# A change to a kernel

A Trainium2 kernel in Tile for eight cores. Each change is traced through the code before it is run; then its result is given, and at the end why.

## The inputs

From the reference program:

~~~python
D_MODEL = 1024
BATCH = 1
SEQ = 512
DEPTH = 2
CTX_LEN = 256
GRID_W = 64
D_MIX = D_MODEL
CONV_CH = D_MIX // 2
RET_HEADS = 4
RET_DK = (D_MIX - CONV_CH) // RET_HEADS
RET_DV = RET_DK
RET_W = RET_HEADS * RET_DV
N_PROJ = 3 * CONV_CH + 4 * RET_W
CHUNK = 128
ROPE_BASE = 10000.0
PEER_HEADS = 8
N_KEYS = 128
N_EXPERTS = N_KEYS * N_KEYS
PEER_TOPK = 16
PEER_DK = 256
PEER_HALF = PEER_DK // 2
PEER_BLOCK = 128
ALPHA = float((2 * DEPTH) ** 0.25)
BETA = float((8 * DEPTH) ** -0.25)
LN_EPS = 1e-5
GN_EPS = 1e-5
kernel_name = 'hybrid_conv_retention_peer_dit'
_drawn_inputs = setup_float32
def setup_float32(seed: int = 0) -> dict:
    key = jax.random.key(0)
    ks = jax.random.split(key, 17)
    n = jax.random.normal
    f32 = jnp.float32
    col_scale = jnp.concatenate([
        jnp.ones((2 * CONV_CH,), f32), jnp.full((CONV_CH,), BETA, f32),
        jnp.ones((2 * RET_W,), f32), jnp.full((RET_W,), BETA, f32),
        jnp.ones((RET_W,), f32)])
    return {
        'x': n(ks[0], (BATCH, SEQ, D_MODEL), f32),
        'c': n(ks[1], (BATCH, D_MODEL), f32),
        'ctx': n(ks[2], (BATCH, CTX_LEN, D_MODEL), f32),
        'c_ctx': n(ks[3], (D_MODEL,), f32),
        'w_mod': n(ks[4], (DEPTH, D_MODEL, 6 * D_MODEL), f32) * D_MODEL ** -0.5,
        'b_mod': 0.02 * n(ks[5], (DEPTH, 6 * D_MODEL), f32),
        'w_in': n(ks[6], (DEPTH, D_MODEL, N_PROJ), f32) * (D_MODEL ** -0.5) * col_scale,
        'conv_w': n(ks[7], (DEPTH, CONV_CH, 3), f32) * 3 ** -0.5,
        'w_out': n(ks[8], (DEPTH, D_MIX, D_MODEL), f32) * (D_MIX ** -0.5) * BETA,
        'ln1_g': 1.0 + 0.02 * n(ks[9], (DEPTH, D_MODEL), f32),
        'ln1_b': 0.02 * n(ks[10], (DEPTH, D_MODEL), f32),
        'peer_wq': n(ks[11], (DEPTH, D_MODEL, PEER_HEADS * PEER_DK), f32) * D_MODEL ** -0.5,
        'peer_keys': n(ks[12], (DEPTH, 2, N_KEYS, PEER_HALF), f32) * PEER_HALF ** -0.5,
        'peer_u': n(ks[13], (DEPTH, N_EXPERTS, D_MODEL), f32) * D_MODEL ** -0.5,
        'peer_v': n(ks[14], (DEPTH, N_EXPERTS, D_MODEL), f32) * BETA,
        'ln2_g': 1.0 + 0.02 * n(ks[15], (DEPTH, D_MODEL), f32),
        'ln2_b': 0.02 * n(ks[16], (DEPTH, D_MODEL), f32),
    }
def setup_float32(seed=0):
    import zlib
    import numpy as np
    out = dict(_drawn_inputs(seed))
    spreads = {}
    factors = {}
    for name, (base, spread) in spreads.items():
        noise = np.random.default_rng([zlib.crc32(name.encode()), seed]).standard_normal(out[name].shape)
        drawn = base * np.exp(spread * noise) if base else spread * noise
        out[name] = jnp.asarray(drawn.astype(out[name].dtype))
    for name, factor in factors.items():
        out[name] = (out[name] * factor).astype(out[name].dtype)
    return out
def setup_inputs():
    return {k: jnp.asarray(v).astype(jnp.bfloat16) for k, v in setup_float32(0).items()}
~~~

## The kernel

This version passes the check below. Parts that the changes do not touch are left out, as marked.

~~~python
import numpy as np
import ml_dtypes
import concourse.bass as bass
from concourse import mybir
from concourse.kernels.custom_comms import mesh
F32 = mybir.dt.float32
BF = mybir.dt.bfloat16
FH = mybir.dt.float16
I32 = mybir.dt.int32
A = mybir.AluOpType
ACT = mybir.ActivationFunctionType
AX = mybir.AxisListType
GROUPS = [list(range(8))]
DEPTH = 2
ALPHA = float((2 * DEPTH) ** 0.25)
EPS = 1e-5
KEEP7 = -128
KEEP8 = -256
TB = 8
def input_shard_spec():
    ax = ("core_a", "core_b", "hbm")
    return {
        "peer_wq": (None, None, ax),
        "peer_u": (None, ax, None),
        "peer_v": (None, ax, None),
    }
def _lat_pos(R, i):
    return (R % 2) * 256 + (R // 2) * 64 + i
def _ctx_pos(R, i):
    return (R % 2) * 128 + (R // 2) * 32 + i
def _tables():
# ... lines 32 to 35 left out
    for m in range(128):
        if m % 64 < 32:
            rm[m + 32, m] = -1.0
        else:
            rm[m - 32, m] = 1.0
    t["rmat"] = rm.astype(np.float16)
# ... lines 42 to 45 left out
    def cs(pos):
        base = np.where(d[:, None] < 64, pos[None, :] // 64, pos[None, :] % 64)
        ang = base * inv[d % 32][:, None]
        return np.stack([np.cos(ang), np.sin(ang)], 1).astype(np.float16)
    t["csk"] = cs(latk)
# ... lines 51 to 55 left out
    for c in range(8):
# ... lines 57 to 60 left out
        def self_decay(s, qq):
            df = qq[None, :] - s[:, None]
            return np.where(df >= 0, np.exp(np.maximum(df, 0) * lf), np.exp(np.maximum(-df, 0) * lb))
        def ctx_decay(l, qq):
            return np.exp((qq[None, :] + 256 - l[:, None]) * lf) + np.exp((512 - qq[None, :] + l[:, None]) * lb)
        for j in range(4):
            blk = self_decay(latk[j * 128:(j + 1) * 128], q)
# ... lines 68 to 76 left out
    t["d1"] = (d1 * scale).astype(bf)
    t["iota7"] = np.broadcast_to(np.tile(np.arange(128, dtype=np.int32), 2)[None], (128, 256)).copy()
    code = [(0, c) for c in range(16)] + [(r, 0) for r in range(1, 16)]
    code += [(1, c) for c in range(1, 8)]
    code += [(r, c) for r in (2, 3) for c in range(1, 5)]
    code += [(r, c) for r in (4, 5, 6, 7) for c in range(1, 3)]
    t["code"] = np.broadcast_to(np.array([r * 16 + c for r, c in code], np.int32)[None], (128, 54)).copy()
    t["io16"] = np.broadcast_to(np.tile(np.arange(16), 16)[None], (128, 256)).astype(bf)
    t["ioT"] = np.broadcast_to(np.repeat(np.arange(128), TB)[None], (128, 128 * TB)).astype(bf)
    return t
def kernel(tc, ins, outs):
    nc = tc.nc
    pid = nc.partition_id()
    hb = pid % 2
    hp = pid // 2
    V, S, G, T = nc.vector, nc.scalar, nc.gpsimd, nc.tensor
    tab = {k: nc.inline_tensor(v, name="tab_" + k) for k, v in _tables().items()}
    with tc.sbuf_pool(name="keep", bufs=1) as keep, tc.psum_pool(name="ps", bufs=1) as psp:
        def mm(shape, dt=F32):
            return psp.tile(shape, dt, tag="mm", bufs=4, name="mm")
        def tpp(shape, dt=BF):
            return psp.tile(shape, dt, tag="tp", bufs=2, name="tp")
        def aux(shape, dt=F32):
            return psp.tile(shape, dt, tag="aux", bufs=2, name="aux")
        def const(nm, shape, dt, src=None, eng=None):
            t = keep.tile(shape, dt, name="c_" + nm)
            (eng or nc.sync).dma_start(out=t[:], in_=tab[nm][:] if src is None else src)
            return t
        def allgather(o, i, split=False):
            if not split:
                mesh.tile_mesh_allgather_device(tc, o, i, "R p c f -> S p c R f", replica_groups=GROUPS)
                return
            oh = [o[:, 4 * k:4 * k + 4] for k in range(2)]
            with tc.collective(replica_groups=GROUPS, shared_outs=oh, sems=2) as cc:
                incs = [cc.remote_dma_broadcast_einops(oh[k], i[:, 4 * k:4 * k + 4], remote_sem=cc.sems[k], repeat="R p c f -> S p c R f") for k in range(2)]
                for k in range(2):
                    cc.wait_inc(cc.sems[k], incs[k], acquire=[oh[k]])
        pc = keep.tile([16, 128], BF, name="pc")
        nc.scalar.dma_start(out=pc[0:8, :], in_=ins["c"][0, :].rearrange("(a p) -> a p", p=128))
        nc.scalar.dma_start(out=pc[8:16, :], in_=ins["c_ctx"][:].rearrange("(a p) -> a p", p=128))
        ident = const("ident", [128, 128], BF, eng=nc.scalar)
        prow = keep.tile([96, 128], BF, name="prow")
        ones_d = keep.tile([128, 128], BF, name="ones_d")
        V.memset(ones_d[:], 1.0 / 1024)
        epst = keep.tile([128, 1], F32, name="epst")
        V.memset(epst[:], EPS)
        epst4 = keep.tile([128, 1], F32, name="epst4")
        V.memset(epst4[:], 4 * EPS)
        mix = keep.tile([128, 4, 2, 2, 96], BF, name="mix")
        G.memset(mix[:], 0.0)
        identh = keep.tile([128, 128], FH, name="identh")
        V.tensor_copy(identh[:], ident[:])
        pv = keep.tile([128, 96], F32, name="pv")
        pv2 = keep.tile([128, 64], F32, name="pv2")
        sc = keep.tile([128, 8, 2], BF, name="sc")
        xa = [keep.tile([128, 8, 32], F32, name=f"xa{g}") for g in range(3)]
        agb = keep.tile([128, 4, 16], F32, name="agb")
        wbuf = keep.tile([128, 512], BF, name="wbuf")
        G.memset(wbuf[:], 1.0)
        mparts = {}
        coef = {}
        ut = [None] * 16
        vt = [None] * 16
        cw = {}
        Mt = [None, None]
        def warm_pe(n):
            ps = mm([128, 512])
            for _ in range(n):
                T.matmul(ps[:], ident[:], wbuf[:], start=True, stop=True)
        def mod_load(l, pool, lo, w, nm, tag, split=2):
            wm = pool.tile([128, 8, w], BF, name=nm, tag=tag)
            wv = ins["w_mod"][l, :, bass.ds(pid * w + lo, w)].rearrange("(c p) n -> p c n", p=128)
            n = 8 // split
            for k in range(split):
                nc.sync.dma_start(out=wm[:, n * k:n * k + n, :], in_=wv[:, n * k:n * k + n, :])
            return wm
        def mod_finish(l, wm, nk, part0, nm):
            ps = aux([128, nk, 2])
            for k in range(nk):
                for c in range(8):
                    T.matmul(ps[:, k, :], wm[:, c, k * 128:(k + 1) * 128], sc[:, c, :], start=c == 0, stop=c == 7)
            own = keep.tile([128, nk * 2], F32, name="mown" + nm)
            V.tensor_copy(own[:], ps[:].rearrange("p a b -> p (a b)"))
            raw = keep.tile([128, 8, nk * 2], F32, name="mraw" + nm)
            mesh.tile_mesh_allgather_device(tc, raw[:], own[:], "R p f -> S p R f", replica_groups=GROUPS)
            def add():
                mt = keep.tile([128, 8 * nk, 2], F32, name="mt" + nm)
                o = 48 * l + 8 * part0
                V.tensor_tensor(
                    mt[:], raw[:].rearrange("p r (a b) -> p (r a) b", b=2),
                    pv[:, o:o + 8 * nk].unsqueeze(2).to_broadcast([128, 8 * nk, 2]), op=A.add)
                for k in range(nk):
                    mparts[l, part0 + k] = mt[:, 8 * k:8 * k + 8, :]
            return add
        def lnp(idx, l):
            return pv2[:, 16 * idx + 8 * l:16 * idx + 8 * l + 8]
        def affine(nm, gidx, l, ms, ml):
            s1 = keep.tile([128, 8, 2], F32, name="afs", tag="afs", bufs=2)
            G.tensor_scalar_add(s1[:], mparts[ml, ms + 1], 1.0)
            g = keep.tile([128, 8, 2], F32, name="afg", tag="afg", bufs=2)
            G.tensor_tensor(g[:], s1[:], lnp(gidx, l).unsqueeze(2).to_broadcast([128, 8, 2]), op=A.mult)
            bb = keep.tile([128, 8, 2], F32, name="afb", tag="afb", bufs=2)
            G.tensor_tensor(bb[:], s1[:], lnp(gidx + 1, l).unsqueeze(2).to_broadcast([128, 8, 2]), op=A.mult)
            b2 = keep.tile([128, 8, 2], F32, name="afb2", tag="afb2", bufs=2)
            G.tensor_tensor(b2[:], bb[:], mparts[ml, ms], op=A.add)
            for sfx, src in (("g", g), ("b", b2)):
                for k in range(2):
                    t = keep.tile([128, 8, 32], FH, name=f"co_{nm}{sfx}{k}", tag=f"co_{nm}{sfx}{k}")
                    G.tensor_copy(t[:], src[:, :, k:k + 1].to_broadcast([128, 8, 32]))
                    coef[nm + sfx, k] = t
        def layer_norm_steps(l, which, g, ysrc, pool, hnm, res, fast=False):
            kind = 1 if g == 2 else 0
            m = mparts[l, 2 if which == 0 else 5][:, :, kind]
            z = pool.tile([128, 8, 32], F32, name="z", tag="z", bufs=3)
            zz = pool.tile([128, 8, 2, 32], BF, name="zz", tag="zz", bufs=3)
            o = 0
            for k in range(2):
                y = ysrc[k]() if callable(ysrc[k]) else ysrc[k]
                n = y.shape[1]
                sl = slice(o, o + n)
                o += n
                V.tensor_tensor(z[:, sl, :], y, m[:, sl].unsqueeze(2).to_broadcast([128, n, 32]), op=A.mult)
                V.tensor_tensor(z[:, sl, :], z[:, sl, :], xa[g][:, sl, :], op=A.add)
                S.activation(zz[:, sl, 1, :], z[:, sl, :], ACT.Square)
                V.tensor_copy(zz[:, sl, 0, :], z[:, sl, :])
                yield
            st = aux([128, 2, 32])
            for c in range(8):
                T.matmul(st[:].rearrange("p a n -> p (a n)"), ones_d[:], zz[:, c, :, :].rearrange("p a n -> p (a n)"), start=c == 0, stop=c == 7)
            musq = pool.tile([128, 32], F32, name="musq", tag="musq", bufs=2)
            S.activation(musq[:], st[:, 0, :], ACT.Square)
            V.tensor_tensor(z[:], z[:], st[:, 0, :].unsqueeze(1).to_broadcast([128, 8, 32]), op=A.subtract)
            var = pool.tile([128, 32], F32, name="var", tag="var", bufs=2)
            V.tensor_tensor(var[:], st[:, 1, :], musq[:], op=A.subtract)
            rstd = pool.tile([128, 32], F32, name="rstd", tag="rstd", bufs=2)
            S.activation(rstd[:], var[:], ACT.Sqrt, bias=epst[:])
            if hnm is None:
                V.tensor_tensor(z[:], z[:], lnp(2, l).unsqueeze(2).to_broadcast([128, 8, 32]), op=A.mult)
                V.reciprocal(rstd[:], rstd[:])
                V.tensor_tensor(z[:], z[:], rstd[:].unsqueeze(1).to_broadcast([128, 8, 32]), op=A.mult)
                t = pool.tile([128, 8, 32], BF, name="xb", tag="h", bufs=2)
                for k in range(2):
                    V.tensor_tensor(t[:, 4 * k:4 * k + 4], z[:, 4 * k:4 * k + 4], lnp(3, l)[:, 4 * k:4 * k + 4].unsqueeze(2).to_broadcast([128, 4, 32]), op=A.add)
                res["t"] = t
                yield
                return
            t = pool.tile([128, 8, 32], FH, name="t", tag="t", bufs=3)
            h = pool.tile([128, 8, 32], FH, name="h", tag="h", bufs=2)
            res["t"], res["h"] = t, h
            rb = rstd[:].unsqueeze(1).to_broadcast([128, 8, 32])
            if fast:
                zg = pool.tile([128, 8, 32], F32, name="zg", tag="zg")
                V.tensor_tensor(zg[:], z[:], coef[hnm + "g", kind][:], op=A.mult)
                yield
                V.reciprocal(rstd[:], rstd[:])
                V.tensor_tensor(h[:], zg[:], rb, op=A.mult)
            else:
                yield
                V.reciprocal(rstd[:], rstd[:])
                V.tensor_tensor(t[:], z[:], rb, op=A.mult)
                V.tensor_tensor(h[:], t[:], coef[hnm + "g", kind][:], op=A.mult)
            res["last"] = V.tensor_tensor(h[:], h[:], coef[hnm + "b", kind][:], op=A.add)
            if fast:
                V.tensor_tensor(t[:], z[:], rb, op=A.mult)
            yield
        def residual(l, which, g, t, eng=None):
            k = 2 * which
            ga = agb[:, k, 8 * l:8 * l + 8].unsqueeze(2).to_broadcast([128, 8, 32])
            ba = agb[:, k + 1, 8 * l:8 * l + 8].unsqueeze(2).to_broadcast([128, 8, 32])
            e = eng or G
            e.tensor_tensor(xa[g][:], t[:], ga, op=A.mult)
            e.tensor_tensor(xa[g][:], xa[g][:], ba, op=A.add)
        us = {}
        SPIN0 = 12
        def load_spin(l, i):
            src = ins["peer_u"][l, i * 128:(i + 1) * 128, :].rearrange("(j b) (c q a) -> q b c j a", j=4, q=4, a=32)
            for q in range(4):
                nc.sync.dma_start(out=us[i][32 * q:32 * q + 32].rearrange("p (c j a) -> p c j a", c=8, j=4), in_=src[q])
        def load_u(l, idx):
            for i in idx:
                us[i] = keep.tile([128, 1024], BF, name=f"us{i}", tag=f"vt{i}")[:]
                if l == 0 and i >= SPIN0:
                    load_spin(l, i)
                    continue
                for k in range(4):
                    nc.sync.dma_start(out=us[i][:, 256 * k:256 * k + 256], in_=ins["peer_u"][l, i * 128:(i + 1) * 128, 256 * k:256 * k + 256])
        def load_u_work(l, pool, tag, bufs, i0):
            t = pool.tile([128, 4, 1024], BF, name="usw", tag=tag, bufs=bufs)
            for i in range(4):
                us[i0 + i] = t[:, i]
                load_spin(l, i0 + i)
        def spin_u(i):
            ut[i] = keep.tile([128, 8, 128], BF, name=f"ut{i}", tag=f"ut{i}")
            V.transpose(ut[i][:].rearrange("p c e -> p (c e)"), us[i])
        def turn_u(idx, eng=None):
            for i in idx:
                ut[i] = keep.tile([128, 8, 128], BF, name=f"ut{i}", tag=f"ut{i}")
                ps = tpp([128, 8, 128])
                for c in range(8):
                    T.transpose(ps[:, c, :], us[i][:, c * 128:(c + 1) * 128], ident[:])
                (eng or (V.tensor_copy if i % 2 else S.copy))(ut[i][:], ps[:])
        def load_v(l, idx=range(16)):
            for i in idx:
                vt[i] = keep.tile([128, 1024], BF, name=f"vt{i}", tag=f"vt{i}")
                for k in range(4):
                    nc.sync.dma_start(out=vt[i][:, 256 * k:256 * k + 256], in_=ins["peer_v"][l, i * 128:(i + 1) * 128, 256 * k:256 * k + 256])
        def fold_load(l, pool, tag, bufs):
            wq = []
            for k in range(2):
                t = pool.tile([128, 4, 256], BF, name="wq", tag=tag, bufs=bufs)
                for e in range(2):
                    nc.sync.dma_start(out=t[:, 2 * e:2 * e + 2], in_=ins["peer_wq"][l, 512 * k + 256 * e:512 * k + 256 * e + 256, :].rearrange("(c p) n -> p c n", p=128))
                wq.append(t)
            ky = pool.tile([128, 2, 128], BF, name="ky", tag="ky")
            nc.sync.dma_start(out=ky[:], in_=ins["peer_keys"][l, :, :, :].rearrange("a n j -> n a j"))
            return wq, ky
        def fold_steps(l, pool, loaded, tag, bufs, ps_, eng):
            wq, ky = loaded
            kps = tpp([128, 2, 128])
            for a in range(2):
                T.transpose(kps[:, a, :], ky[:, a, :], ident[:])
            kT = pool.tile([128, 2, 128], BF, name="kyT", tag="kyT")
            S.copy(kT[:], kps[:])
            wqT = []
            for a in range(2):
                ps = tpp([128, 8, 128])
                for c in range(8):
                    T.transpose(ps[:, c, :], wq[c // 4][:, c % 4, a * 128:(a + 1) * 128], ident[:])
                t = pool.tile([128, 8, 128], BF, name="wqT", tag=tag, bufs=bufs)
                (S.copy if a or l else V.tensor_copy)(t[:], ps[:])
                wqT.append(t)
            yield
            m = keep.tile([128, 8, 256], FH, name="Mt", tag="Mt")
            for c2 in range(4):
                ps = ps_([128, 2, 2, 128])
                for ci in range(2):
                    for a in range(2):
                        T.matmul(ps[:, ci, a, :], wqT[a][:, 2 * c2 + ci, :], kT[:, a, :], start=True, stop=True)
                eng[c2](m[:, 2 * c2:2 * c2 + 2, :], ps[:].rearrange("p c a n -> p c (a n)"))
            Mt[l] = m
            yield
        def win_one(l, W, k):
            wv = ins["w_in"][l, :, :].rearrange("(c p) (s h j) -> p c s h j", p=128, s=7, h=4)
            for e in range(2):
                nc.sync.dma_start(out=W[k][:, 4 * e:4 * e + 4], in_=wv[:, 4 * e:4 * e + 4, k, bass.ds(hp, 1), :].rearrange("p c o j -> p c (o j)"))
        def load_win(l, pool, order):
            if l == 0:
                W = [pool.tile([128, 8, 128], BF, name=f"win{k}", tag=f"win{k}")[:] for k in range(7)]
            else:
                wt = pool.tile([128, 7, 8, 128], BF, name="winx", tag="wx")
                W = [wt[:, k] for k in range(7)]
            for k in order:
                win_one(l, W, k)
            return W
        def load_wout(l, pool, tag, bufs):
            wv = ins["w_out"][l, :, :].rearrange("(c p) n -> p c n", p=128)
            wo = []
            for k in range(2):
                t = pool.tile([128, 4, 1024], BF, name="wo", tag=tag, bufs=bufs)
                for q in range(4):
                    for e in range(2):
                        nc.sync.dma_start(out=t[:, q, 512 * e:512 * e + 512], in_=wv[:, 4 * k + q, 512 * e:512 * e + 512])
                wo.append(t)
            return wo
        def conv_weights(l):
            t = keep.tile([128, 3], BF, name=f"cwb{l}")
            nc.sync.dma_start(out=t[:], in_=ins["conv_w"][l, bass.ds(hp * 128, 128), :])
            f = keep.tile([128, 3], F32, name=f"cwf{l}")
            V.tensor_copy(f[:], t[:])
            cw[l] = f
        def mixer(l, pool, W, wo, hg, hctx, hcw, dt_, tg):
            with_ctx = hcw is not None
            nq = 384 if with_ctx else 256
            nb = nq // 128
            def qcols(g, c):
                return hg[g][:, c].rearrange("p (q b) f -> p q b f", b=2)[:, :, bass.ds(hb, 1), :].rearrange("p q o f -> p q (o f)")
            def kcols(g, c):
                return hg[g][:, c].rearrange("p r f -> p (r f)")
            def qproj(ps, s, cwide, ctx=with_ctx):
                for g in range(2):
                    o = ps[:, g * 128:(g + 1) * 128].rearrange("p (q f) -> p q f", f=32)
                    for c in range(8):
                        T.matmul(o, W[s][:, c, :], qcols(g, c), start=c == 0, stop=c == 7)
                if ctx:
                    n = 130 if cwide else 128
                    for c in range(8):
                        T.matmul(ps[:, 256:256 + n], W[s][:, c, :], hcw(c) if cwide else hcw(c)[:, 1:129], start=c == 0, stop=c == 7)
            kT = pool.tile([128, 768], FH, name="kT")
            qT = pool.tile([128, nq], FH, name="qT")
            vT = pool.tile([128, 6, 128], FH, name="vT")
            P = pool.tile([128, 1792 if with_ctx else 1536], BF, name="P")
            sg = pool.tile([128, nq], F32, name="sg")
            zl = pool.tile([128, 4, 66], FH, name="zl")
            V.memset(zl[:], 0.0)
            R = {}
            def rope(dst, ps, cos, sin):
                raw = pool.tile([128, 256], FH, name="raw", tag="raw", bufs=2)
                S.copy(raw[:], ps)
                yield
                rp = mm([128, 256])
                T.matmul(rp[:], rmat[:], raw[:], start=True, stop=True)
                t1 = pool.tile([128, 256], F32, name="t1", tag=tg["t1"], bufs=2)
                V.tensor_tensor(t1[:], ps, cos, op=A.mult)
                t2 = pool.tile([128, 256], F32, name="t2", tag=tg["t2"], bufs=2)
                V.tensor_tensor(t2[:], rp[:], sin, op=A.mult)
                V.tensor_tensor(dst, t1[:], t2[:], op=A.add)
            def key_steps(g):
                kps = mm([128, 256])
                for c in range(8):
                    T.matmul(kps[:], W[4][:, c, :], kcols(g, c), start=c == 0, stop=c == 7)
                sl = slice(256 * g, 256 * g + 256)
                yield from rope(kT[:, sl], kps[:], csk[:, 0, sl], csk[:, 1, sl])
                yield
            def drive(gen, stepwise):
                if stepwise:
                    return gen
                for _ in gen:
                    pass
            def key_group(g, stepwise=False):
                return drive(key_steps(g), stepwise)
            def queries(stepwise=False):
                return drive(query_steps(), stepwise)
            def query_steps():
                qps = mm([128, 256])
                qproj(qps, 3, False, False)
                yield from rope(qT[:, 0:256], qps[:, 0:256], csq[:, 0, :], csq[:, 1, :])
                yield
            def queries_ctx():
                ps = mm([128, 128])
                for c in range(8):
                    T.matmul(ps[:], W[3][:, c, :], hcw(c)[:, 1:129], start=c == 0, stop=c == 7)
                S.copy(qT[:, 256:384], ps[:])
            def values(copy=True):
                vps = mm([128, 4, 128])
                for j in range(4):
                    for c in range(8):
                        T.matmul(vps[:, j, :], kcols(j // 2, c)[:, (j % 2) * 128:(j % 2) * 128 + 128], W[5][:, c, :], start=c == 0, stop=c == 7)
                if not copy:
                    return lambda: S.copy(vT[:, 0:4, :], vps[:])
                S.copy(vT[:, 0:4, :], vps[:])
            def ctx_kv(mid=None):
                kcps = mm([128, 256])
                for c in range(8):
                    T.matmul(kcps[:], W[4][:, c, :], hctx(c), start=c == 0, stop=c == 7)
                S.copy(kT[:, 512:768], kcps[:])
                vps2 = mm([128, 2, 128])
                for j in range(2):
                    if j == 1 and mid is not None:
                        mid()
                    for c in range(8):
                        T.matmul(vps2[:, j, :], hctx(c)[:, j * 128:(j + 1) * 128], W[5][:, c, :], start=c == 0, stop=c == 7)
                S.copy(vT[:, 4:6, :], vps2[:])
            def scores(jj):
                sps = mm([128, 512])
                for k in range(2):
                    j = 2 * jj + k
                    T.matmul(sps[:, k * 256:(k + 1) * 256], kT[:, j * 128:(j + 1) * 128], qT[:, 0:256], start=True, stop=True)
                V.tensor_tensor(P[:, jj * 512:(jj + 1) * 512], sps[:], dt_[:, jj * 512:(jj + 1) * 512], op=A.mult)
            def ctx_scores():
                sps = mm([128, 256])
                for j in range(2):
                    T.matmul(sps[:, j * 128:(j + 1) * 128], kT[:, 512 + j * 128:640 + j * 128], qT[:, 256:384], start=True, stop=True)
                V.tensor_tensor(P[:, 1536:1792], sps[:], dt_[:, 1536:1792], op=A.mult)
            def gate():
                gps = mm([128, nq])
                qproj(gps, 6, False)
                th = pool.tile([128, nq], F32, name="th", tag=tg["t1"], bufs=2)
                S.activation(th[:], gps[:], ACT.Tanh, scale=0.5)
                V.scalar_tensor_tensor(sg[:], th[:], 1.0, gps[:], op0=A.add, op1=A.mult)
            def mslot(a, lo, hi):
                return mix[:, :, bass.ds(hb, 1), a, lo:hi].rearrange("p q o f -> p q (o f)")
            def attend_steps():
                ops = mm([128, nb, 128])
                for b in range(nb):
                    if b < 2:
                        for j in range(6):
                            T.matmul(ops[:, b, :], P[:, j * 256 + b * 128:j * 256 + b * 128 + 128], vT[:, j, :], start=j == 0, stop=j == 5)
                    else:
                        for j in range(2):
                            T.matmul(ops[:, b, :], P[:, 1536 + j * 128:1664 + j * 128], vT[:, 4 + j, :], start=j == 0, stop=j == 1)
                bst = pool.tile([128, nb, 6], F32, name="bst")
                bag = pool.tile([128, nb, 2], F32, name="bag")
# ... lines 459 to 462 left out
                rs = pool.tile([128, nb], F32, name="grs")
                S.activation(rs[:], bag[:, :, 1], ACT.Sqrt, bias=epst4[:], scale=4.0)
                yield
                V.reciprocal(rs[:], rs[:])
                on = pool.tile([128, nb, 128], FH, name="on")
                otp = tpp([128, nb, 128], FH)
                for b in range(nb):
                    V.tensor_scalar(on[:, b, :], ops[:, b, :], bag[:, b, 0:1], rs[:, b:b + 1], op0=A.subtract, op1=A.mult)
                yield
                for b in range(nb):
# ... lines 473 to 475 left out
                yield
            nw = 386 if with_ctx else 256
            def convproj(s):
                ps = mm([128, nw])
                qproj(ps, s, True)
                return ps
            def v4(ap):
                return ap.rearrange("p (g q f) -> p q g f", g=2, q=4)
            def conv_steps():
                hxp = convproj(2)
                hx = pool.tile([128, nw], F32, name="hx", tag=tg["t2"], bufs=2)
# ... lines 487 to 491 left out
                if with_ctx:
                    zc = pool.tile([128, 130], FH, name="zc")
# ... lines 494 to 501 left out
                y = pool.tile([128, nq], F32, name="yconv", tag=tg["t2"], bufs=2)
# ... lines 503 to 511 left out
            def attend(stepwise=False):
                return drive(attend_steps(), stepwise)
            def conv(stepwise=False):
                return drive(conv_steps(), stepwise)
            n = 96 if with_ctx else 64
            def exchange():
                mr = pool.tile([128, 8, 192], BF, name="mr", tag=tg["mr"][0], bufs=tg["mr"][1])
                mesh.tile_mesh_alltoall_device(tc, mr[:], mix[:].rearrange("p q b a f -> p (q b) (a f)"), replica_groups=GROUPS)
                R["mr"] = mr
# ... lines 521 to 535 left out
        def topk(l, poolc, hg, out, hold=False):
            w = 32
            nt = 8 * w // 128
            nr = 128 // w
            pss = [(tpp if hold else aux)([128, 256], F32) for _ in range(nt)]
            for half in range(2):
                for t in range(nt):
# ... lines 543 to 546 left out
            S1 = keep.tile([128, nt, 2, 16], F32, name="S1", tag="S1", bufs=2)
            pks = []
            for t in range(nt):
                pk = pool.tile([128, 256], F32, name="pk", tag="pk", bufs=2)
# ... lines 551 to 554 left out
            for t in range(nt):
                pk = pks[t]
                wk = pool.tile([128, 256], F32, name="wk", tag="wk", bufs=2)
# ... lines 558 to 565 left out
            Ii = pool.tile([128, nt, 2, 16], I32, name="Ii", tag="Ii")
            V.tensor_scalar(Ii[:], S1[:].bitcast(I32), 127, None, op0=A.bitwise_and)
            Ib = pool.tile([128, nt, 2, 16], BF, name="Ib", tag="Ib")
            V.tensor_copy(Ib[:], Ii[:])
            cd = pool.tile([128, nt, 54], F32, name="cd", tag="cd")
            def blk(o, r0, nr_, c0, ncol):
                V.tensor_tensor(
                    cd[:, :, o:o + nr_ * ncol].rearrange("p t (r c) -> p t r c", r=nr_),
                    S1[:, :, 0, r0:r0 + nr_].unsqueeze(3).to_broadcast([128, nt, nr_, ncol]),
                    S1[:, :, 1, c0:c0 + ncol].unsqueeze(2).to_broadcast([128, nt, nr_, ncol]), op=A.add)
            blk(0, 0, 1, 0, 16)
            blk(16, 1, 15, 0, 1)
            blk(31, 1, 1, 1, 7)
            blk(38, 2, 2, 1, 4)
            blk(46, 4, 4, 1, 2)
            V.scalar_tensor_tensor(cd[:].bitcast(I32), cd[:].bitcast(I32), KEEP8, code[:].unsqueeze(1).to_broadcast([128, nt, 54]), op0=A.bitwise_and, op1=A.bitwise_or)
            C = pool.tile([128, nt, 16], F32, name="C", tag="C")
            cw_ = pool.tile([128, nt, 54], F32, name="cdw", tag="cdw")
# ... lines 584 to 589 left out
            lst = pool.tile([128, 3, nt, 16], BF, name="lst", tag="lst")
            e0 = pool.tile([128, nt, 16], F32, name="e0", tag="e0")
            V.tensor_tensor(e0[:], C[:], C[:, :, 0:1].to_broadcast([128, nt, 16]), op=A.subtract)
            th = pool.tile([128, nt, 16], F32, name="eth", tag="eth")
            S.activation(th[:], e0[:], ACT.Tanh, scale=0.5)
            e1 = pool.tile([128, nt, 16], F32, name="e1", tag="e1")
            V.tensor_scalar(e0[:], th[:], -1.0, 1.0, op0=A.mult, op1=A.add)
            V.reciprocal(e0[:], e0[:])
            V.scalar_tensor_tensor(e1[:], th[:], 1.0, e0[:], op0=A.add, op1=A.mult)
            sm = pool.tile([128, nt], F32, name="sm", tag="sm")
            V.tensor_reduce(sm[:], e1[:], axis=AX.X, op=A.add)
            rc = pool.tile([128, nt], F32, name="rc", tag="rc")
            V.reciprocal(rc[:], sm[:])
            V.tensor_tensor(lst[:, 2], e1[:], rc[:].unsqueeze(2).to_broadcast([128, nt, 16]), op=A.mult)
            rci = pool.tile([128, 2, nt, 16], I32, name="rci", tag="rci")
            V.tensor_scalar(rci[:, 0], C[:].bitcast(I32), 4, 15, op0=A.logical_shift_right, op1=A.bitwise_and)
            V.tensor_scalar(rci[:, 1], C[:].bitcast(I32), 15, None, op0=A.bitwise_and)
            rcb = pool.tile([128, 2, nt, 16], BF, name="rcb", tag="rcb")
            V.tensor_copy(rcb[:], rci[:])
            for a in range(2):
                eq = pool.tile([128, nt, 16, 16], BF, name="eq", tag="oa", bufs=2)
                V.tensor_tensor(eq[:], rcb[:, a].unsqueeze(3).to_broadcast([128, nt, 16, 16]),
                                io16[:].rearrange("p (j r) -> p j r", r=16).unsqueeze(1).to_broadcast([128, nt, 16, 16]), op=A.is_equal)
                pr = pool.tile([128, nt, 16, 16], BF, name="pr", tag="ob", bufs=2)
                V.tensor_tensor(pr[:], eq[:], Ib[:, :, a, :].unsqueeze(2).to_broadcast([128, nt, 16, 16]), op=A.mult)
                with nc.allow_low_precision("small integers are exact"):
                    V.tensor_reduce(lst[:, a], pr[:], axis=AX.X, op=A.add)
            yield
            src = pool.tile([16, 8, 3, w], BF, name="lsrc", tag="lsrc")
# ... lines 619 to 623 left out
            dst = pool.tile([128, 3, w], BF, name="ldst", tag="ldst")
# ... lines 625 to 627 left out
        def gates_matrix(dst, pool, out):
            w = 32
            gs = pool.tile([128, 8, 16, w], BF, name="gs", tag="gr", bufs=3)
            for tb in range(w // TB):
                ts_ = slice(tb * TB, (tb + 1) * TB)
                iv = ioT[:].rearrange("p (i t) -> p i t", t=TB)
                oa = pool.tile([128, 128, TB], BF, name="oa", tag="oa", bufs=2)
                V.tensor_tensor(oa[:], dst[0][:, 0, ts_].unsqueeze(1).to_broadcast([128, 128, TB]), iv, op=A.is_equal)
                ob = pool.tile([128, 128, TB], BF, name="ob", tag="ob", bufs=2)
                V.tensor_tensor(ob[:], dst[0][:, 1, ts_].unsqueeze(1).to_broadcast([128, 128, TB]), iv, op=A.is_equal)
                V.tensor_tensor(oa[:], oa[:], dst[0][:, 2, ts_].unsqueeze(1).to_broadcast([128, 128, TB]), op=A.mult)
                for t4 in range(TB // 4):
                    ps = aux([128, 4, 128])
# ... lines 641 to 645 left out
            gr = pool.tile([128, 8, 16, w], BF, name="gr", tag="gr", bufs=3)
# ... lines 647 to 650 left out
        def new_act(pool):
            return pool.tile([128, 16, 8, 32], BF, name="act", tag="act", bufs=2)
        def unit_in(act, hg, i):
            ps = mm([128, 256])
            for c in range(8):
                T.matmul(ps[:], ut[i][:, c, :], hg[:, c].rearrange("p r f -> p (r f)"), start=c == 0, stop=c == 7)
            S.activation(act[:, i].rearrange("p r f -> p (r f)"), ps[:], ACT.Gelu)
        def weigh(act, gr):
            for i in range(0, 16, 4):
                V.tensor_tensor(act[:, i:i + 4], act[:, i:i + 4], gr[0][:, :, i:i + 4, :].rearrange("p r i t -> p i r t"), op=A.mult)
        def unit_out(pool, act, m, half, st, cut):
            if half == 0:
                if m in (0, cut):
                    st["n"] = n = cut if m == 0 else 8 - cut
                    st["m0"] = m
                    st["fs"] = pool.tile([128, 8, n, 32], BF, name="fs", tag="fs", bufs=2)
                st["ps"] = mm([128, 256])
            ps = st["ps"]
            for i in range(8 * half, 8 * half + 8):
                T.matmul(ps[:], vt[i][:, m * 128:m * 128 + 128], act[:, i].rearrange("p r f -> p (r f)"), start=i == 0, stop=i == 15)
            if half == 1:
                S.copy(st["fs"][:, :, m - st["m0"], :], ps[:].rearrange("p (r f) -> p r f", f=32))
        def reduce_scatter(pool, st, ys):
            fr = pool.tile([128, st["n"], 32], BF, name="fr", tag="fr", bufs=4)
            mesh.tile_mesh_reducescatter_device(tc, fr[:].rearrange("p m f -> p (m f)"), st["fs"][:].rearrange("p s m f -> p s (m f)"), "R p S f -> S p f", op=A.add, replica_groups=GROUPS)
            ys.append(fr[:])
        def exchange_sum(pool, st, ys):
            n = st["n"]
            fx = pool.tile([128, 8, n, 32], BF, name="fx", tag="fs", bufs=2)
            mesh.tile_mesh_alltoall_device(
                tc, fx[:].rearrange("p r m f -> p r (m f)"), st["fs"][:].rearrange("p s m f -> p s (m f)"), replica_groups=GROUPS)
            def total():
                ps = mm([128, n, 32])
                for r in range(8):
                    T.matmul(ps[:].rearrange("p m f -> p (m f)"), ident[:], fx[:, r].rearrange("p m f -> p (m f)"), start=r == 0, stop=r == 7)
                return ps[:]
            ys.append(total)
        def run(units, hooks):
            for k, u in enumerate(units):
                for f in hooks.get(k, ()):
                    f()
                u()
            for f in hooks.get(len(units), ()):
                f()
        def outs_units(pool, act, st, cut=4):
            return [(lambda m=m, hf=hf: unit_out(pool, act(), m, hf, st, cut)) for m in range(8) for hf in range(2)]
        hshape = [128, 8, 8, 32]
        def htile(g, nm):
            return keep.tile(hshape, FH, name=nm, tag="h" + "ABC"[g])
        with tc.sbuf_pool(name="mix0", bufs=1) as mp:
            ENG = {mybir.EngineType.PE, mybir.EngineType.Activation, mybir.EngineType.DVE, mybir.EngineType.Pool}
            wmA = mod_load(0, mp, 0, 256, "wmA", "wmA", 2)
            nc.sync.dma_start(out=prow[:], in_=ins["b_mod"][:, :].rearrange("l (a p) -> (l a) p", p=128))
            xt = [keep.tile([128, 1024], BF, name=f"xr{j}", tag=f"vt{j}") for j in range(6)]
# ... lines 705 to 707 left out
            W = load_win(0, mp, (4,))
# ... lines 709 to 716 left out
            dt0 = mp.tile([128, 1792], BF, name="dt0")
# ... lines 718 to 721 left out
            prow2 = keep.tile([64, 128], BF, name="prow2")
            cwb = []
            for l in range(2):
                t = keep.tile([128, 3], BF, name=f"cwb{l}")
# ... lines 726 to 737 left out
            ioT = keep.tile([128, 128 * TB], BF, name="c_ioT")
# ... lines 739 to 742 left out
            with tc.manual_schedule(engines=ENG):
                tp = tpp([128, 96])
                T.transpose(tp[:, 0:16], pc[:], ident[0:16, 0:16])
                th0 = keep.tile([128, 16], F32, name="th0")
                S.activation(th0[:], tp[:, 0:16], ACT.Tanh, scale=0.5)
                sc0 = keep.tile([128, 16], F32, name="sc0")
                V.scalar_tensor_tensor(sc0[:], th0[:], 1.0, tp[:, 0:16], op0=A.add, op1=A.mult)
                V.tensor_scalar(sc[:].rearrange("p c k -> p k c"), sc0[:].rearrange("p (k c) -> p k c", k=2), 0.5, None, op0=A.mult)
                hg = [htile(g, f"hm{g}") for g in range(2)]
                hc = keep.tile([128, 8, 258], FH, name="hc", tag="hC")
# ... lines 753 to 756 left out
                xT = mp.tile([128, 8, 8, 64], BF, name="xT")
                xTc = mp.tile([128, 8, 256], BF, name="xTc")
                def turn_x(j):
                    dst = xT[:, :, 2 * j:2 * j + 2, :].rearrange("p c r f -> p c (r f)") if j < 4 else xTc[:, :, (j - 4) * 128:(j - 3) * 128]
                    for k, eng in enumerate((S.copy, V.tensor_copy)):
                        ps = (aux if k else tpp)([128, 4, 128], BF)
                        for c in range(4):
                            T.transpose(ps[:, c, :], xt[j][:, (4 * k + c) * 128:(4 * k + c + 1) * 128], ident[:])
                        eng(dst[:, 4 * k:4 * k + 4], ps[:])
# ... lines 766 to 771 left out
                m1p = keep.tile([128, 8, 2], F32, name="m1p")
                V.tensor_scalar(m1p[:], mparts[0, 1], 1.0, None, op0=A.add)
                m0 = mparts[0, 0]
                turn_x(2)
                turn_x(3)
                warm_pe(3)
                for g in range(2):
                    for c in (0, 1, 6, 2, 3, 7, 4, 5):
                        if c in (4, 5):
                            S.activation(hg[g][:, c], xT[:, c, :, 32 * g:32 * g + 32], ACT.Identity, scale=m1p[:, c, 0:1], bias=m0[:, c, 0:1])
                            continue
                        e = G if c >= 6 else V
                        e.tensor_scalar(hg[g][:, c], xT[:, c, :, 32 * g:32 * g + 32], m1p[:, c, 0:1], m0[:, c, 0:1], op0=A.mult, op1=A.add)
                def ctx_h(cs):
                    for c in cs:
                        if c < 4:
                            V.tensor_scalar(hc[:, c, 1:257], xTc[:, c, :], m1p[:, c, 1:2], m0[:, c, 1:2], op0=A.mult, op1=A.add)
                        else:
                            S.activation(hc[:, c, 1:257], xTc[:, c, :], ACT.Identity, scale=m1p[:, c, 1:2], bias=m0[:, c, 1:2])
                M = mixer(0, mp, W, wo, hg, lambda c: hc[:, c, 1:257], lambda c: hc[:, c, bass.ds(hb * 128, 130)], dt0,
                          {"t1": "t1", "t2": "t2", "mr": ("mr", 1)})
# ... lines 793 to 811 left out
                for l in range(2):
                    f = keep.tile([128, 3], F32, name=f"cwf{l}")
                    V.tensor_copy(f[:], cwb[l][:])
                    cw[l] = keep.tile([128, 3, 128], FH, name=f"cwd{l}")
# ... lines 816 to 822 left out
                warm0 = keep.tile([128, 1], F32, name="warm0")
                S.activation(warm0[:], epst[:], ACT.Sqrt)
                next(at)
                add0b = mod_finish(0, wmB, 4, 2, "0b")
# ... lines 827 to 846 left out
                def ship(g):
                    h2.append(htile(g, f"h2_{g}"))
                    allgather(h2[g][:], RR[g]["h"][:])
                LA, LB, LC = lns
# ... lines 851 to 870 left out
                next(LC)
                S.activation(warm0[:], epst[:], ACT.Gelu)
                next(tkA)
                next(LC)
                ship(2)
                UT0 = 3
                for g in range(3):
                    residual(0, 0, g, RR[g]["t"], V if g == 2 else None)
                R0 = RR[2]
        with tc.sbuf_pool(name="work", bufs=1, reuse_waits="tile") as wp:
            wcell.append(wp)
            load_v(0, range(6))
            wm1 = wp.tile([128, 8, 768], BF, name="wm1", tag="wx")
# ... lines 884 to 886 left out
            load_v(0, range(6, 16))
            h1 = [None] * 3
            def steps(gen):
                return lambda: next(gen)
            def finish0(g, ys, res):
                h1[g] = htile(g, f"h1_{g}")
                allgather(h1[g][:], res["h"][:])
                if g < 2:
                    residual(0, 1, g, res["t"])
            with tc.manual_schedule(engines=ENG):
                D, GR, Y, R = ([] for _ in range(3)), ([] for _ in range(3)), ([] for _ in range(3)), ({} for _ in range(3))
                D, GR, Y, R = list(D), list(GR), list(Y), list(R)
# ... lines 899 to 902 left out
                acts = {}
                st = {}
                def first_in(g, i):
                    if i == 0:
                        acts[g] = new_act(wp)
                    unit_in(acts[g], h2[g], i)
                def ins_units(g):
                    return [(lambda i=i: first_in(g, i)) for i in range(16)]
                units = ins_units(0) + ins_units(1) + outs_units(wp, lambda: acts[0], st) + ins_units(2) + outs_units(wp, lambda: acts[1], st) + outs_units(wp, lambda: acts[2], st)
                def rs(g):
                    return lambda: reduce_scatter(wp, st, Y[g])
                L1 = {}
                def mod1():
                    L1["mod"] = mod_finish(1, wm1, 6, 0, "1")
                def mod1b():
                    L1["mod"]()
                    affine("h2", 2, 0, 0, 1)
                hooks = {
# ... lines 921 to 936 left out
                    88: [rs(2)],
                    96: [lambda: exchange_sum(wp, st, Y[2])],
                }
                for k in range(UT0, SPIN0):
                    j = max(k - 2, 1)
                    hooks[j] = hooks.get(j, []) + [lambda k=k: turn_u((k,), S.copy)]
                dt1 = wp.tile([128, 1536], BF, name="dt1")
                def loads1():
                    L1["W"] = load_win(1, wp, (4, 3, 5, 6, 2, 1, 0))
                    nc.sync.dma_start(out=dt1[:], in_=tab["d1"][bass.ds(pid, 1), :, :].rearrange("o p n -> (o p) n"))
# ... lines 947 to 949 left out
                for k in range(12):
                    j = 70 + k if k < 8 else 80 + k
                    hooks[j] = hooks.get(j, []) + [lambda k=k: spin_u(k)]
                hooks[62] = hooks.get(62, []) + [lambda: L1.update(fold=fold_load(1, wp, "oa", 2))]
                hooks[81] = hooks.get(81, []) + [lambda: L1.update(wo=load_wout(1, wp, "act", 2)), lambda: affine("h1", 0, 1, 3, 1)]
                def gate1():
                    L1["M"] = mixer(1, wp, L1["W"], L1["wo"], h1, lambda c: h1[2][:, c].rearrange("p r f -> p (r f)"), None, dt1,
                                    {"t1": "pk", "t2": "wk", "mr": ("gr", 3)})
                    L1["M"]["gate"]()
# ... lines 959 to 961 left out
                M = L1["M"]
# ... lines 963 to 969 left out
                warm = wp.tile([128, 1], F32, name="warm")
                S.activation(warm[:], epst[:], ACT.Sqrt)
                vcopy = M["values"](False)
                next(lnC)
# ... lines 974 to 1001 left out
                RR = [{}, {}]
                LA, LB = [layer_norm_steps(1, 0, g, [y[:, :, 32 * g:32 * g + 32] for y in ys], wp, "h1", RR[g], g == 0) for g in range(2)]
                def ship1(g):
                    h2.append(htile(g, f"h3_{g}"))
                    allgather(h2[g][:], RR[g]["h"][:], g == 0)
# ... lines 1007 to 1027 left out
            def final(g, res):
                xb = res["t"]
                if g == 0:
                    xs["f"] = wp.tile([64, 1024], BF, name="xf", tag="oa", bufs=2)
                    xs["g"] = wp.tile([64, 8, 1024], BF, name="xg", tag="wx")
# ... lines 1033 to 1045 left out
                for c in cut:
                    for b in range(2):
                        (nc.scalar if g and b else nc.sync).dma_start(out=ov[g][:, b, :, c], in_=xv[:, b, :, c])
                yield
            with tc.manual_schedule(engines=ENG):
                D, GR, Y, R = [[], []], [[], []], [[], []], [{}, {}]
                D = D1
                tkA, tkB = tk1, topk(1, lambda: wp, h2[1], D[1])
                gaA, gaB = [gates_matrix(D[g], wp, GR[g]) for g in range(2)]
                lnA, lnB = [layer_norm_steps(1, 1, g, Y[g], wp, None, R[g]) for g in range(2)]
                fiA, fiB = [final(g, R[g]) for g in range(2)]
                acts = {}
                st = {}
                units = ins_units(0) + ins_units(1) + outs_units(wp, lambda: acts[0], st) + outs_units(wp, lambda: acts[1], st, 5)
                hooks = {
                    0: [steps(tkA)],
# ... lines 1062 to 1072 left out
                    58: [rs(1)],
                    64: [lambda: exchange_sum(wp, st, Y[1]), steps(fiA), steps(lnB), steps(lnB), steps(lnB), steps(fiB)],
                }
                run(units, hooks)
~~~

## The check

Each version is built for the chip and then run in the instruction-level simulator with its race detector on. The run must end, and the outputs must be finite and agree with the reference within bounds. A version can fail by a data race, a semaphore race, a deadlock, NaN or inf, wrong values, a read of memory that it has not written, or a refusal by the build. The simulator fills memory that was never written with NaN and refuses most reads of bytes that still belong to an earlier tile. Tile gives a tile its slot at its first write; tiles of one tag take their slots in the order in which the code first writes them, while other ready work may be reordered; a deadlock over slots is found when the kernel is built.

## Change 1, to the kernel above

~~~diff
--- before.py
+++ after.py
@@ -204,15 +204,18 @@
             for c in range(8):
                 T.matmul(st[:].rearrange("p a n -> p (a n)"), ones_d[:], zz[:, c, :, :].rearrange("p a n -> p (a n)"), start=c == 0, stop=c == 7)
             musq = pool.tile([128, 32], F32, name="musq", tag="musq", bufs=2)
-            S.activation(musq[:], st[:, 0, :], ACT.Square)
-            V.tensor_tensor(z[:], z[:], st[:, 0, :].unsqueeze(1).to_broadcast([128, 8, 32]), op=A.subtract)
+            V.tensor_copy(musq[:], st[:, 0, :])
             var = pool.tile([128, 32], F32, name="var", tag="var", bufs=2)
-            V.tensor_tensor(var[:], st[:, 1, :], musq[:], op=A.subtract)
+            V.tensor_tensor(var[:], musq[:], musq[:], op=A.mult)
+            V.tensor_tensor(var[:], st[:, 1, :], var[:], op=A.subtract)
             rstd = pool.tile([128, 32], F32, name="rstd", tag="rstd", bufs=2)
-            S.activation(rstd[:], var[:], ACT.Sqrt, bias=epst[:])
+            if hnm is None:
+                G.tensor_scalar(rstd[:], var[:], EPS, -0.5, op0=A.add, op1=A.pow)
+            else:
+                S.activation(rstd[:], var[:], ACT.Sqrt, bias=epst[:])
+            V.tensor_tensor(z[:], z[:], musq[:].unsqueeze(1).to_broadcast([128, 8, 32]), op=A.subtract)
             if hnm is None:
                 V.tensor_tensor(z[:], z[:], lnp(2, l).unsqueeze(2).to_broadcast([128, 8, 32]), op=A.mult)
-                V.reciprocal(rstd[:], rstd[:])
                 V.tensor_tensor(z[:], z[:], rstd[:].unsqueeze(1).to_broadcast([128, 8, 32]), op=A.mult)
                 t = pool.tile([128, 8, 32], BF, name="xb", tag="h", bufs=2)
                 for k in range(2):
~~~

### Trace

1. The diff has one place, the statistics part of `layer_norm_steps`, taken here in four pieces.
 - `musq` [128,32] F32, tag `musq`, bufs 2: ScalarE squaring of `st[:, 0, :]` becomes a VectorE copy, so the tile holds the mean.
 - `var` [128,32], tag `var`: now written twice, first mean squared, then `st[:, 1, :]` minus itself in place.
 - `rstd` [128,32]: for `hnm is None`, GpSimd computes add then pow; otherwise the ScalarE Sqrt remains.
 - The subtraction on `z` [128,8,32] moves below `rstd` and reads `musq` instead of `st`; `V.reciprocal` leaves the `hnm is None` branch. No tag, tile shape, semaphore or yield is added.

2. Copy of the mean. `V.tensor_copy(musq[:], st[:, 0, :])` reads fp32 columns 0..31 of an `aux` PSUM tile [128,2,32] and writes 128 bytes per partition to SBUF. The producers are the eight matmuls with `start=c == 0, stop=c == 7` over `ones_d`, which holds 1/1024. Over 8 chunks times 128 partitions this gives the mean of 1024 features on every partition. At c=0 the group opens, c=3 adds, c=7 ends it. The `zz` operand is written before the matmuls, slot 0 by V and slot 1 by S. Bytes, name and order agree: `st` slot 0 is the mean and slot 1 the mean square.

3. Does `musq` have a reader that still wants the square? The old reader was the `var` subtraction, and it is replaced. The new readers are `V.tensor_tensor(var[:], musq[:], musq[:], op=A.mult)` and the `z` subtraction. No printed later line of the generator names `musq`. Closed by those two lines.

4. Variance. First write: var = mean². Second: `V.tensor_tensor(var[:], st[:, 1, :], var[:], op=A.subtract)` = E[z²] − mean², in the right order of operands. There is one PSUM input and one SBUF input; the Trainium skill's PSUM page allows VectorE at most one tensor input from PSUM, so this is legal. The in-place operand has identical address and step, element for element, so no element is overwritten before its read. The read of `var` after its write on the same engine is a case the VectorE page says the DRAIN does not protect, but both accesses go through the tile `var`, and the framework emits the semaphores for tracked accesses. The order is thus enforced.

5. The PSUM bank. Formerly S and V both read `st`; now only V reads it, after the PE group. No ScalarE access to this bank is left in this generator, so the collision surface shrinks. The `aux` slot is released after V's `var` subtraction, earlier than or equal to before.

6. `G.tensor_scalar(rstd[:], var[:], EPS, -0.5, op0=A.add, op1=A.pow)`. Is GpSimd allowed these operands? `var` and `rstd` come from `pool.tile` of an SBUF pool, so the rule that GpSimd cannot access PSUM is kept. Both are F32, 32 elements per partition, with two immediates. The skill does not list the ALU operations per engine, so pow on this engine rests on the enumeration `A.pow`; the two-op form of `tensor_scalar` on Pool is already used through `e = G if c >= 6 else V`. This remains a residual build question rather than a seen fault.

7. Values of that line: (var + 1e-5)^(-0.5), which is the reciprocal of sqrt(var + eps). `EPS = 1e-5` equals the fill of `epst`. Could the base be negative, giving NaN? `zz` is bf16, so E[z²] and mean carry relative error near 2^-9; z is ALPHA (about 1.41) times a normalized stream plus a branch, so its variance is of order one or more with a small mean. The base stays far from zero. With var 2 the result is 0.707, finite.

8. Is the reciprocal removed only where pow made it redundant? For `hnm is None`, the next use is `z[:] * rstd`, and `rstd` is already inverse. For `hnm` set, `rstd` is sqrt(var + eps), and both the `fast` and the other branch still hold `V.reciprocal(rstd[:], rstd[:])`. Each path inverts exactly once.

9. The moved `z` subtraction. Its inputs are `z` and `musq` broadcast with `unsqueeze(1)`, shape [128,8,32], with zero step in dim 1 as `st` had. The first consumers of centred `z` are `V.tensor_tensor(z[:], z[:], lnp(2, l)...)`, `zg`, and the non-fast `t`. All stand below it, and no yield lies between. The PE reads `zz`, not `z`, so moving it changes no other reader. Both SBUF inputs start at partition 0, one quadrant, so the cross-quadrant hang of the VectorE page does not arise.

10. Can the new G instruction make a cycle under `manual_schedule`? `hnm=None` occurs only in `lnA, lnB` of layer 1. G waits for V's `var`; V next subtracts `z` and multiplies by `lnp(2, l)` without needing G, then waits for G's `rstd`. All follow program order on their queues, so the printed edges point forward. Hooks left out may place other Pool work before it, and these cannot be judged, but earlier program work cannot wait on this later line by a printed edge. DVE and Pool share ports as a lock, which costs time only.

11. Slots: tags `musq`, `var`, `rstd` keep bufs 2. For lnA and lnB, two generations fit at once; a third would wait for release by readers earlier in the same queues. `musq` now lives until the `z` subtraction in the same chunk, and is never held across a yield.

12. Table state: the final norm no longer uses Sqrt or Square in this place, except the Square of `z` into `zz`. Preloads such as `warm` write their own tiles and merely become less useful.

13. The riskiest new access is the Pool write of `rstd` followed by V's read; the tracked tile and the line `V.tensor_tensor(z[:], z[:], rstd[:]...)` after it close the order. The algebra is preserved on all three branches. The sole leftover is whether the build accepts pow on Pool. The forecast is a pass.

Verdict before the run: it passes the check (chance of passing: 87 in 100).

### Result

The version was refused by the build.

~~~text
AssertionError: tensor_scalar on nc.gpsimd: op0=add and op1=pow must each be one of bypass, add, subtract, mult, max, min, is_equal, is_gt, is_ge, is_le, is_lt, the Pool engine's TENSOR_SCALAR op set (neuron-cc: NCC_IXCG966 "Instruction engine check failed (Pool)"; a bit-vector op pair is a Vector-engine-only form there, NCC_IBIR766). not_equal and the bit-vector ops run on nc.vector.tensor_scalar; divide, pow, mod and abs_max on neither engine's tensor_scalar
~~~

## Trying a fix

The message refuses `tensor_scalar` on `nc.gpsimd` with `op0=add` and `op1=pow`: pow is outside the Pool engine's set, and neither Pool nor Vector has it in `tensor_scalar`. Step 6 left this open; here the build decides it. The line is the added `G.tensor_scalar(rstd[:], var[:], EPS, -0.5, op0=A.add, op1=A.pow)`, reached when `hnm is None`; no other printed line uses pow. A repair has to supply 1/sqrt(var + EPS) there. Moving the line to `V` meets the same refusal, so only this line is undone: the ScalarE Sqrt with `bias=epst[:]` serves both cases. It yields the root, not its inverse, so the `V.reciprocal` that the change removed has to return before the multiplication. The SBUF mean, the VectorE square and the late subtraction stay.

~~~diff
--- before.py
+++ after.py
@@ -210,11 +210,9 @@
             V.tensor_tensor(var[:], st[:, 1, :], var[:], op=A.subtract)
             rstd = pool.tile([128, 32], F32, name="rstd", tag="rstd", bufs=2)
-            if hnm is None:
-                G.tensor_scalar(rstd[:], var[:], EPS, -0.5, op0=A.add, op1=A.pow)
-            else:
-                S.activation(rstd[:], var[:], ACT.Sqrt, bias=epst[:])
+            S.activation(rstd[:], var[:], ACT.Sqrt, bias=epst[:])
             V.tensor_tensor(z[:], z[:], musq[:].unsqueeze(1).to_broadcast([128, 8, 32]), op=A.subtract)
             if hnm is None:
                 V.tensor_tensor(z[:], z[:], lnp(2, l).unsqueeze(2).to_broadcast([128, 8, 32]), op=A.mult)
+                V.reciprocal(rstd[:], rstd[:])
                 V.tensor_tensor(z[:], z[:], rstd[:].unsqueeze(1).to_broadcast([128, 8, 32]), op=A.mult)
                 t = pool.tile([128, 8, 32], BF, name="xb", tag="h", bufs=2)
~~~

No pow remains, and the Sqrt and reciprocal are forms the passing kernel already used on the same tiles. Each branch inverts `rstd` once. No tile, tag or slot is added; `musq` keeps the mean until the subtraction, within one step of the generator. What the refusal may have hidden is a fault in the in-place `var` update or the moved `z` subtraction, but both are tracked and in forward order. A pass is very likely. Chance of passing: 95 in 100.

The patched version passed the check.

The pass confirms that the build accepts the version without pow and that the outputs stay within bounds; the patched version was not run on a chip. The patch cures the fault. It gives up the part of the change that moved the final norm's inverse root from ScalarE and VectorE to GpSimd. The retained copy, square and moved subtraction passed together; no run tested either edit or any of those lines alone.

## Why change 1 failed

The rule comes from the build's message: each operation of a `tensor_scalar` must belong to the set of the engine that issues it. The message gives the set for Pool, `pow` is not in it, and `tensor_scalar` on the Vector engine refuses `pow` too. Before the change the root came from a `Sqrt` activation on ScalarE and its inverse from `V.reciprocal`, so the power never had to be an operation of a `tensor_scalar`.

On a chip. The build refuses this version, so no program exists and nothing reaches a chip.

The trace in hindsight. Step 6 reached the deciding line and went wrong: "pow on this engine rests on the enumeration `A.pow`". A member of `AluOpType` does not show that every engine's `tensor_scalar` accepts it. The step's support, `e = G if c >= 6 else V`, uses only `op0=A.mult, op1=A.add`, so it shows the two-op form and not pow. The step called this a residual build question, and step 13 then forecast a pass over it.

The printed code gave a warning short of proof: no printed line of the passing kernel uses pow, and `layer_norm_steps` makes its inverse root by a `Sqrt` activation followed by `V.reciprocal`. That supports suspicion; the message settles it.

Step 5 says `st` is released earlier than or equal to before. Its last reader was, and still is, the `var` subtraction on `V`, now with two more `V` instructions to wait for, and one large one fewer. The code does not settle which release comes first, and nothing in the verdict depends on it.

Step 9 is wrong that no yield lies between the moved subtraction and its consumers. A `yield` stands before `V.tensor_tensor(t[:], z[:], rb, op=A.mult)` in the branch that is not `fast`, and another before the `t` multiplication of the `fast` branch. Both stood there before the change, with `z` already centred, so the values are the same.

Step 12 calls preloads such as `warm` less useful, but the printed `warm` activation stands before `next(lnC)`, and step 10 itself limits the changed path to `lnA` and `lnB` of layer 1, so the `Sqrt` of that norm stays. None of these slips bears on the refusal.

To carry over. When a change gives a `tensor_scalar` a new ALU operation or moves it to another engine, check each operation against the set which that engine accepts; its presence in the enum, or a use of the same form with add and mult, does not show it legal.
